# A change to a kernel

A Trainium2 kernel in Tile. Each change is traced through the code before it is run; then its result is given, and at the end why.

## The inputs

From the reference program:

~~~python
D_MODEL = 1024
BATCH = 1
SEQ = 1024
DEPTH = 1
CHUNK = 64
N_META = 16
Q_BLOCK = 128
EPS = 1e-6
MLA_HEADS = 8
MLA_Q_RANK = 384
MLA_KV_RANK = 256
MLA_NOPE = 128
MLA_ROPE = 64
MLA_V = 128
ROPE_HALF = MLA_ROPE // 2
ROPE_THETA = 10000.0
GLA_HEADS = 4
GLA_DK = D_MODEL // 2
GLA_DV = D_MODEL
GLA_HK = GLA_DK // GLA_HEADS
GLA_HV = GLA_DV // GLA_HEADS
GLA_GATE_RANK = 16
GLA_TAU = 16.0
GLA_CHUNK = 16
PEER_HEADS = 8
PEER_NKEYS = 128
PEER_EXPERTS = PEER_NKEYS * PEER_NKEYS
PEER_QDIM = 256
PEER_HALF = PEER_QDIM // 2
PEER_TOPK = 16
PEER_BLOCK = 16
SPLITS = (MLA_Q_RANK, MLA_KV_RANK, MLA_ROPE, GLA_DK, GLA_DK, GLA_DV, GLA_GATE_RANK, GLA_DV, D_MODEL, D_MODEL)
D_IN = MLA_Q_RANK + MLA_KV_RANK + MLA_ROPE + 2 * GLA_DK + GLA_DV + GLA_GATE_RANK + GLA_DV + 2 * D_MODEL
kernel_name = "hybrid_mla_gla_peer_meta_chunk_causal"
_drawn_inputs = setup_inputs
def setup_inputs(seed: int = 0) -> dict:
    key = jax.random.key(seed)
    ks = jax.random.split(key, 24)
    f32 = jnp.float32
    def nrm(k, shape, fan_in):
        return jax.random.normal(k, shape, f32) * (fan_in ** -0.5)
    def gain(k, shape):
        return 1.0 + 0.02 * jax.random.normal(k, shape, f32)
    return {
        "x": jax.random.normal(ks[0], (BATCH, SEQ, D_MODEL), f32),
        "meta": jax.random.normal(ks[1], (N_META, D_MODEL), f32),
        "norm_mix": gain(ks[2], (DEPTH, D_MODEL)),
        "w_in": nrm(ks[3], (DEPTH, D_MODEL, D_IN), D_MODEL),
        "mla_q_norm": gain(ks[4], (DEPTH, MLA_Q_RANK)),
        "mla_w_uq": nrm(ks[5], (DEPTH, MLA_Q_RANK, MLA_HEADS * (MLA_NOPE + MLA_ROPE)), MLA_Q_RANK),
        "mla_kv_norm": gain(ks[6], (DEPTH, MLA_KV_RANK)),
        "mla_w_ukv": nrm(ks[7], (DEPTH, MLA_KV_RANK, MLA_HEADS * (MLA_NOPE + MLA_V)), MLA_KV_RANK),
        "qn_nope": gain(ks[8], (DEPTH, MLA_NOPE)),
        "qn_pe": gain(ks[9], (DEPTH, MLA_ROPE)),
        "kn_nope": gain(ks[10], (DEPTH, MLA_NOPE)),
        "kn_pe": gain(ks[11], (DEPTH, MLA_ROPE)),
        "gla_w_a2": nrm(ks[12], (DEPTH, GLA_GATE_RANK, GLA_DK), GLA_GATE_RANK),
        "gla_b_a": 0.1 * jax.random.normal(ks[13], (DEPTH, GLA_DK), f32),
        "gla_norm": gain(ks[14], (DEPTH, GLA_HV)),
        "w_o_mla": nrm(ks[15], (DEPTH, MLA_HEADS * MLA_V, D_MODEL), MLA_HEADS * MLA_V),
        "w_o_gla": nrm(ks[16], (DEPTH, GLA_DV, D_MODEL), GLA_DV),
        "w_out": nrm(ks[17], (DEPTH, D_MODEL, D_MODEL), D_MODEL),
        "norm_ffn": gain(ks[18], (DEPTH, D_MODEL)),
        "peer_w_q": nrm(ks[19], (DEPTH, D_MODEL, PEER_HEADS * PEER_QDIM), D_MODEL),
        "peer_keys": nrm(ks[20], (DEPTH, 2, PEER_NKEYS, PEER_HALF), PEER_HALF),
        "peer_u": nrm(ks[21], (DEPTH, PEER_EXPERTS, D_MODEL), D_MODEL),
        "peer_v": nrm(ks[22], (DEPTH, PEER_EXPERTS, D_MODEL), PEER_HEADS),
    }
def setup_inputs(seed=0):
    import zlib
    import numpy as np
    out = dict(_drawn_inputs(seed))
    spreads = {}
    factors = {'mla_q_norm': 8.0,
     'mla_kv_norm': 7.638,
     'qn_nope': 8.0,
     'qn_pe': 8.0,
     'kn_nope': 8.0,
     'kn_pe': 8.0,
     'gla_norm': 30.12,
     'gla_b_a': 4.179,
     'norm_ffn': 8.0}
    for name, (base, spread) in spreads.items():
        noise = np.random.default_rng([zlib.crc32(name.encode()), seed]).standard_normal(out[name].shape)
        drawn = base * np.exp(spread * noise) if base else spread * noise
        out[name] = __import__('jax').numpy.asarray(drawn.astype(out[name].dtype))
    for name, factor in factors.items():
        out[name] = (out[name] * factor).astype(out[name].dtype)
    return out
~~~

## The kernel

This version passes the check below. Parts that the changes do not touch are left out, as marked.

~~~python
import math
from contextlib import ExitStack
import numpy as np
import concourse.bass as bass
import concourse.tile as tile
from concourse import mybir
from concourse.bass_utils import run_bass_kernel_spmd
F32 = mybir.dt.float32
F32R = mybir.dt.float32r
BF16 = mybir.dt.bfloat16
I32 = mybir.dt.int32
U32 = mybir.dt.uint32
AF = mybir.ActivationFunctionType
ALU = mybir.AluOpType
AX = mybir.AxisListType
PSUM = bass.MemoryType.PSUM
DRAM = bass.MemoryType.DRAM
P = 128
D = 1024
T = 1024
NM = 16
L = T + NM
NB = T // P
EPS = 1e-6
HA = 8
NC = D // P
GB = 4
GT = GB * P
TOPK = 16
NK = 128
LEVELS = (64, 32, 16, 8, 4, 2, 1)
NGB = 3
DB = list(range(GB, NB)) + list(range(NGB, GB))
ND = len(DB) * P
HD = ND // 2
EG = 4
NLEAD = 54
PACE, LAG = True, True
NAT, NCF, CFP = 6, 6, 0
WLP = 1.0
LEFT = 2
QP = 1
OHP = 3
NGF, NOG, PRV = 1, 2, 2
VL, FGB = 1, "fg"
BA = 2221
BB = 3221
BANKS = [dict(zip(("S", "tr", "mm", "pv"), map(int, str(x)))) for x in (BA, BB)]
NGA, NGR, F_MLA = 14, 14, 0.9
RA0, NRU, NLATE = 7, 22, 5
R_MLA, R_MIX, R_ROUTE, R_BUILD, R_DENSE = 0.0, 1.5, 0.6, 2.0, 3.0
class Layer:
    def __init__(self, tc, a):
        self.tc = tc
        self.nc = tc.nc
        self.a = a
        self.uid = 0
    def uname(self, s):
        self.uid += 1
        return f"{s}_{self.uid}"
    def t(self, pool, shape, dt, tag, bufs=None):
        return pool.tile(shape, dt, tag=tag, name=self.uname(tag), bufs=bufs)
    def split(self, hi, lo, src, eng=None):
        self.pace = self.nc.scalar.copy(hi, src)
        i = (eng or self.nc.vector).tensor_tensor(lo, src, hi.bitcast(F32), ALU.subtract)
        if eng is None:
            self.dve_last = i
    def mm3(self, ps, lh, ll, rh, rl, start, stop):
        mm = self.nc.tensor.matmul
        first = mm(ps, lh, rh, start=start, stop=False)
        mm(ps, lh, rl, start=False, stop=False)
        self.pe_last = mm(ps, ll, rh, start=False, stop=stop)
        return first
    def after(self, i, j, sync=False):
        cls = mybir.DependencyClass.Sync if sync else mybir.DependencyClass.NoSync
        self.tc.add_manual_dep(i.ins, j.ins.name, mybir.DependencyInfo(cls, mybir.DependencyReason.DATA), reason="pace of the gathers")
    def rstd(self, pool, ms, n, tag):
        nc = self.nc
        v = self.t(pool, [P, n], F32, tag + "v")
        nc.vector.tensor_scalar(v, ms, EPS, None, ALU.add)
        r = self.t(pool, [P, n], F32, tag + "r")
        nc.gpsimd.tensor_tensor(r, v, self.mhalf[:, :n], ALU.pow)
        return r
    def gather(self, out, table, idx):
        i = self.nc.gpsimd.indirect_dma_start(out=out, out_offset=None, in_=self.a[table], in_offset=bass.IndirectOffsetOnAxis(ap=idx, axis=0))
        if PACE:
            self.after(i, self.pace, True)
    def consts(self, const):
        nc, a = self.nc, self.a
        self.lmask = const.tile([P, len(LEVELS), 64], U32, name="lmask")
        self.dmask = const.tile([P, P], U32, name="dmask")
        self.glan = const.tile([P, 2], F32, name="glan")
        self.S = [const.tile([P, 256], F32, name=f"S{h}") for h in range(4)]
        self.A = const.tile([P, GB, P], F32, name="A")
        self.cz = [const.tile([P, 544], F32, name=f"cz{i}") for i in range(1)]
        self.keysT = const.tile([P, 2, NK], F32, name="keysT")
        self.iota = const.tile([P, NK], F32, name="iota")
        nc.sync.dma_start(self.lmask, a["lmask"])
        nc.sync.dma_start(self.dmask, a["dmask"])
        nc.sync.dma_start(self.glan, a["gla_norm"])
        nc.vector.tensor_scalar(self.glan, self.glan, 0.5, None, ALU.mult)
        nc.vector.memset(self.A, 0.0)
        for t in self.cz:
            nc.gpsimd.memset(t, 0.0)
        nc.sync.dma_start(self.keysT, a["keysT"])
        self.bcast_row(self.iota, a["iota"], NK)
    def row_norm(self, pool, small, xt, gain):
        nc = self.nc
        jk = self.t(pool, [P, D], BF16, self.nj, 1 if self.nj == "nj" else 2)
        ms = self.t(small, [P, 1], F32, "nms")
        nc.scalar.activation(jk, xt, AF.Square, scale=1.0 / 32.0, accum_out=ms)
        r = self.rstd(small, ms, 1, "n")
        nc.vector.scalar_tensor_tensor(xt, xt, r, gain, ALU.mult, ALU.mult)
        return xt
    def transpose_split(self, psum, n, hi, lo):
        nc = self.nc
        for h in range(2):
            ps = self.t(psum, [P, 4, P], F32, "tr")
            for j in range(4):
                c = 4 * h + j
                nc.tensor.transpose(ps[:, j], n[:, c * P:(c + 1) * P], self.ident)
            self.split(hi[:, 4 * h:4 * h + 4, :], lo[:, 4 * h:4 * h + 4, :], ps)
    def bcast_row(self, tile_, ap, n):
        self.nc.sync.dma_start(tile_, ap.partition_broadcast(P))
    def build(self, debug=None):
# ... lines 126 to 132 left out
        self.raws = {}
        self.picks = {}
        with ExitStack() as ctx:
            tc, nc, a = self.tc, self.nc, self.a
            const = self.pool(ctx, "const")
            self.ident = const.tile([P, P], F32, name="ident")
            nc.sync.dma_start(self.ident, a["ident"])
            self.mhalf = const.tile([P, 16], F32, name="mhalf")
            nc.vector.memset(self.mhalf, -0.5)
            self.ba = const.tile([P, 4], F32, name="ba")
            nc.sync.dma_start(self.ba, a["gla_b_a"])
            self.scan0 = const.tile([P, GT], BF16, name="scan0")
            nc.vector.memset(self.scan0, 1.0)
            nc.vector.memset(self.scan0.rearrange("p (c t) -> p c t", t=P)[:, :, 0:1], 0.0)
            dram = ctx.enter_context(tc.tile_pool(name="dram", bufs=1, space=DRAM))
            dt = lambda n, s: dram.tile(s, F32, name=n)
# ... lines 149 to 159 left out
            self.d_gab = dt("d_gab", [2, 2 * NC, P, GT])
            self.d_h = dt("d_h", [T, D])
            self.d_n2 = dt("d_n2", [T, D])
            self.d_act = dt("d_act", [NLEAD, P, ND])
            self.d_n2t = dt("d_n2t", [2, P, NC, ND - GT]) if ND > GT else None
# ... lines 165 to 167 left out
            with ExitStack() as c0:
                nA = self.pool(c0, "nA")
                self.nh = nA.tile([P, NC, GT], F32R, name="nhA")
                self.nl = nA.tile([P, NC, GT], F32R, name="nlA")
                self.nmh = nA.tile([P, NC, NM], F32R, name="nmh")
                self.nml = nA.tile([P, NC, NM], F32R, name="nml")
                self.nm = nA.tile([P, NC, NM], F32, name="nm")
                with ExitStack() as c:
                    self.mla(0, c)
                self.consts(const)
                self.gp = self.pool(ctx, "gath", side="right")
                with ExitStack() as c:
                    self.mix_pools(c)
                    self.mix(0)
                    self.run(self.out_proj(0))
                    self.run(self.norm_ffn(0))
                    if not NGF:
                        self.fetch_n(self.nh, self.nl)
                    keys = self.gate_keys()[NGF:NGR]
                    self.route(0, {hp: keys[hp - RA0:hp - RA0 + 1] if hp < 15 else keys[max(15 - RA0, 0):] for hp in range(RA0, 16)}, self.lead_gate)
                    self.tokens_last()
            self.G = self.gather_all(list(range(NGB)))
            self.rate = R_MLA
            with ExitStack() as c:
                self.mh = self.pool(c, "mh", 2)
                self.mla(1, c)
            self.accp = self.pool(ctx, "accp", space=PSUM, side="right")
            with ExitStack() as c0:
                self.pb = self.pool(c0, "pb")
                self.wp = self.pool(c0, "wB", 2, side="right")
                with ExitStack() as c:
                    self.arp = self.pool(c0, "arpB", 2)
                    with self.tc.high_priority(offset=2500):
                        self.load_n(c)
                    self.mix_pools(c)
                    self.rate = R_MIX
# ... lines 204 to 212 left out
    def pool(self, ctx, name, bufs=1, **k):
        return ctx.enter_context(self.tc.tile_pool(name=name, bufs=bufs, reuse_waits="tile", **k))
    def bg(self, n):
        self.owed += n
        while self.owed >= 1.0:
            self.owed -= 1.0
            if self.G is not None:
                next(self.G, None)
    def gate_keys(self):
        return [("w_ga", o) for o in range(NC)] + [("w_gb", o) for o in range(NC)]
    def raw_gate(self, g, i, nxt, bank, n, lag=False):
        wh, wl = self.weights(self.gate_keys()[i], nxt)
        ps = self.t(self.psum, [P, 512], F32, bank, n)
        for c in range(NC):
            s = slice(c * P, (c + 1) * P)
            main = self.pe_last
            first = self.mm3(ps, wh[:, s], wl[:, s], self.nh[:, c], self.nl[:, c], c == 0, c == NC - 1)
            if lag:
                self.after(first, main)
                self.pe_last = main
            if c % 2 == 1 and c < NC - 1:
                yield
        sg = self.t(self.wk, [P, GT], F32, "sg", 3)
        self.nc.scalar.copy(sg, ps)
        self.nc.sync.dma_start(self.d_gab[g, i], sg)
        yield
    def raw_gates(self, g, rng, last, bank, n, lag=False):
        keys = self.gate_keys()
        for i in rng:
            yield from self.raw_gate(g, i, keys[i + 1] if i + 1 in rng else last, bank, n, lag)
    def gate(self, g, i):
        sg = self.t(self.wk, [P, GT], F32, "sg", 3)
        self.nc.sync.dma_start(sg, self.d_gab[g, i])
        self.nc.scalar.activation(sg, sg, AF.Tanh, scale=0.5)
        return sg
    def beside(self, n):
        self.fowed += n
        while self.fowed >= 1.0:
            self.fowed -= 1.0
            if self.F is not None:
                next(self.F, None)
    def mla(self, grp, ctx):
        nc, a = self.nc, self.a
        self.grp = grp
        self.nkeys = NM + GT * (grp + 1)
        self.nj = "nj"
        first = self.pool(ctx, "mpk")
        self.pkh = first.tile([P, self.nkeys], F32R, name=f"pkh{grp}")
        self.pkl = first.tile([P, self.nkeys], F32R, name=f"pkl{grp}")
        self.gn = first.tile([P, 2], F32, name=f"gn{grp}")
        self.mrow = first.tile([1, P], BF16, name=f"mrow{grp}")
        self.mone = first.tile([1, 64], BF16, name=f"mone{grp}")
        keep = self.pool(ctx, "mkeep")
        self.cqh = keep.tile([P, 3, GT], F32R, name=f"cqh{grp}")
        self.cql = keep.tile([P, 3, GT], F32R, name=f"cql{grp}")
        nck = NM + GT if grp == 0 else GT
        self.ckh = keep.tile([P, 2, nck], F32R, name=f"ckh{grp}")
        self.ckl = keep.tile([P, 2, nck], F32R, name=f"ckl{grp}")
        self.qtab = keep.tile([P, GB, 2, 64], F32, name=f"qtab{grp}")
        nc.vector.memset(self.mrow, 0.0)
        nc.vector.memset(self.mrow[:, 0:64], -1e30)
        nc.vector.memset(self.mone, 1.0)
        self.wq, self.wkv, self.q, self.kv, self.fp, self.wraw = {}, {}, {}, {}, {}, {}
        if grp == 0:
            nc.sync.dma_start(self.gn[:, 0:1], a["qn_nope"])
            nc.sync.dma_start(self.gn[:, 1:2], a["kn_nope"])
            self.mwr = self.pool(ctx, "mwr", 1)
            with ExitStack() as c:
                self.psum = self.pool(c, "lpsum", 2, space=PSUM)
                self.mla_latents(c)
        else:
            lat = self.d_lat.bitcast(F32R)
            loads = [(self.ckh, lat[:, 6:8]), (self.ckl, lat[:, 8:10]), (self.cqh, lat[:, 0:3]), (self.cql, lat[:, 3:6]),
                     (self.pkh, self.d_pk[0].bitcast(F32R)), (self.pkl, self.d_pk[1].bitcast(F32R))]
            prev = None
            for to, src in loads:
                prev, old = nc.gpsimd.dma_start(to, src), prev
                if old is not None:
                    self.after(prev, old)
            self.mla_ready = prev
            nc.sync.dma_start(self.gn[:, 0:1], a["qn_nope"])
            nc.sync.dma_start(self.gn[:, 1:2], a["kn_nope"])
            gpe = keep.tile([P, 64], F32, name="gpeB")
            self.bcast_row(gpe, a["qn_pe"], 64)
            nc.sync.dma_start(self.qtab, a["rtab"][:, GB:NB])
            nc.gpsimd.tensor_tensor(self.qtab, self.qtab, gpe[:, None, None, :].broadcast_to([P, GB, 2, 64]), ALU.mult)
        self.psum = self.pool(ctx, "mpsum", 2, space=PSUM)
        self.mw0 = self.pool(ctx, "mw0", 2, **(dict(side="right") if grp else {}))
        if grp:
            self.mwr = self.mw0
        self.load_wkv(0)
        self.load_wq(0)
        if grp == 0:
            self.wk = self.wp = self.pool(ctx, "fw", 2)
            self.F = self.raw_gates(0, range(NGA), None, FGB, BANKS[0].get(FGB, 1), True)
            self.fowed = 0.0
        with ExitStack() as c:
            self.mla_heads(c)
            if grp == 0:
                self.run(self.F)
                self.F = None
    def rope(self, pool, y, tab, out, n, dup):
        nc = self.nc
        t1 = self.t(pool, [P, n, 64], F32, "rp1")
        t2 = self.t(pool, [P, n, 64], F32, "rp2")
        cb = tab[:, 0:1, :].broadcast_to([P, n, 64])
        nc.vector.tensor_tensor(t1, y, cb, ALU.mult)
        for (d0, s0) in ((0, 32), (32, 0)):
            sb = tab[:, 1:2, s0:s0 + 32].broadcast_to([P, n, 32])
            nc.vector.tensor_tensor(t2[:, :, d0:d0 + 32], y[:, :, s0:s0 + 32], sb, ALU.mult)
        nc.vector.tensor_tensor(out, t1[:, :, None, :].broadcast_to([P, n, dup, 64]),
                                t2[:, :, None, :].broadcast_to([P, n, dup, 64]), ALU.add)
    def mla_latents(self, ctx):
        tc, nc, a = self.tc, self.nc, self.a
        small, psum = self.small, self.psum
        wk = self.pool(ctx, "wcw", 2)
        wp = self.pool(ctx, "wc")
        gain = wp.tile([P, D], F32, name="gmix")
        gq = wp.tile([P, 384], F32, name="gq")
        gkv = wp.tile([P, 256], F32, name="gkv")
        gpe = wp.tile([P, 2, 64], F32, name="gpe")
        rtab = wp.tile([P, NB + 1, 2, 64], F32, name="rtab")
        ktab = wp.tile([P, NB + 1, 2, 64], F32, name="ktab")
        wch = wp.tile([P, NC, 720], F32R, name="wch")
        wcl = wp.tile([P, NC, 720], F32R, name="wcl")
        xt, nt, ps, lat = {}, {}, {}, {}
        order = [NB] + list(range(NB))
        def load(b):
            xt[b] = self.t(wk, [P, D], F32, "xt", 3)
            if b == NB:
                nc.vector.memset(xt[b], 0.0)
                nc.sync.dma_start(xt[b][:NM], a["meta"])
            else:
                nc.sync.dma_start(xt[b], a["x"][b * P:(b + 1) * P, :])
        def norm(b):
            self.row_norm(wk, small, xt[b], gain)
# ... lines 349 to 363 left out
        def proj(b):
            nh, nl = nt.pop(b)
            p = ps[b] = [None if b == NB else self.t(psum, [P, 512], F32, "L", 4), self.t(psum, [P, 512], F32, "L", 4)]
            for c in range(NC):
                for i, (c0, w) in enumerate(((0, 384), (384, 336))):
                    if b == NB and i == 0:
                        continue
                    self.mm3(p[i][:, :w], nh[:, c], nl[:, c], wch[:, c, c0:c0 + w], wcl[:, c, c0:c0 + w], c == 0, c == NC - 1)
# ... lines 372 to 503 left out
    def merge(self, main, fill):
        main, fill = list(main), list(fill)
        n, k = max(len(main), 1), len(fill)
        for i in range(n):
            if main:
                main[i]()
            for x in fill[i * k // n:(i + 1) * k // n]:
                x()
            self.bg(self.rate)
            self.beside(F_MLA)
    def fill_proj(self, it, bank="mm"):
        (self.q_proj if it[0] == "q" else self.kv_proj)(*it[1:], bank)
    def fill_post(self, it):
        (self.q_post if it[0] == "q" else self.kv_post)(*it[1:])
    def fill_steps(self, items, bank):
        n = 2
        for k in range(len(items) + n):
            if k < len(items):
                self.fill_proj(items[k], bank)
            if k >= n:
                self.fill_post(items[k - n])
    def raw_wq(self, hp):
        raw = self.t(self.mwr, [P, 3, 384], F32, "wqr", 1)
        self.nc.sync.dma_start(raw, self.a["w_uq"][hp])
        return raw
    def raw_wkv(self, h):
        raw = self.t(self.mwr, [P, 2, 256], F32, "wkr", 1)
        self.nc.sync.dma_start(raw, self.a["w_ukv"][h])
        return raw
    def load_wq(self, hp):
        nc, wk = self.nc, self.mw0
        raw = self.wraw.pop(("q", hp), None) or self.raw_wq(hp)
        wh = self.t(wk, [P, 3, 384], F32R, "wqh", 1)
        wl = self.t(wk, [P, 3, 384], F32R, "wql", 1)
        self.split(wh, wl, raw, nc.gpsimd if self.grp == 0 or hp else None)
        self.wq[hp] = wh, wl
    def pair_tiles(self, hp):
        qh = self.t(self.mh, [P, 2, GT], F32R, "qh")
        ql = self.t(self.mh, [P, 2, GT], F32R, "ql")
        qp = self.t(self.mh, [P, 2, GT], F32R, "qp")
        self.q[hp] = qh, ql, qp
    def load_wkv(self, h):
        nc, wk = self.nc, self.mw0
        raw = self.wraw.pop(("kv", h), None) or self.raw_wkv(h)
        wh = self.t(wk, [P, 2, 256], F32R, "wkh")
        wl = self.t(wk, [P, 2, 256], F32R, "wkl")
        self.split(wh, wl, raw, nc.gpsimd if self.grp == 0 or h else None)
        self.wkv[h] = wh, wl
# ... lines 552 to 565 left out
        nc, wk, small = self.nc, self.mw, self.small
        wh, wl = self.wkv[h]
        kh, kl, vh, vl = self.kv[h]
        nb, rows = (1, NM) if b == NB else (2, P)
# ... lines 570 to 573 left out
        vb = b + 1 if b < NB else 0
# ... lines 575 to 597 left out
        nb, rows = (1, NM) if b == NB else (2, P)
# ... lines 599 to 612 left out
        nc, wk, small = self.nc, self.mw, self.small
# ... lines 614 to 648 left out
    def scores(self, h, g):
        nc, wk, small = self.nc, self.mw, self.small
# ... lines 651 to 653 left out
        scale = 192.0 ** -0.5
        pn, steps = {}, []
        def piece(b, st, k0):
            qs = slice((b - GB * self.grp) * P, (b - GB * self.grp + 1) * P)
            E = NM + P * (b + 1)
# ... lines 659 to 704 left out
    def mix_pools(self, ctx):
        if self.grp == 0:
            self.g1 = self.pool(ctx, "yA")
        self.psum = self.pool(ctx, "gpsum", 2, space=PSUM)
        self.wk = self.pool(ctx, "gw", 2)
        if self.grp == 0:
            self.arp = self.pool(ctx, "arpA", 2)
        if self.grp == 0:
            self.wp = self.wk
        self.nj = "gt"
        with self.tc.high_priority(offset=400):
            self.ya = self.load_ya(self.grp)
    def load_n(self, ctx):
        nc = self.nc
        self.g1 = self.pool(ctx, "g1")
        self.y_tiles()
        self.nh = self.t(self.g1, [P, NC, GT], F32R, "nh")
        self.nl = self.t(self.g1, [P, NC, GT], F32R, "nl")
        self.fetch_n(self.nh, self.nl)
    def fetch_n(self, nh, nl):
        nc = self.nc
        for i, x in enumerate((nh, nl)):
            for b in range(GB):
                nc.gpsimd.dma_start(x[:, :, b * P:(b + 1) * P], self.d_n[i, b].rearrange("p (c t) -> p c t", t=P).bitcast(F32R))
    def values(self, h, g, pn):
        nc, wk = self.nc, self.mw
        kh, kl, vh, vl = self.kv[h]
        nkb = 2 * g + 3
        last = nkb - 1
        st = {}
        def turn(kc):
            if kc == 0:
                st["y"] = self.t(self.psum, [P, 512], F32, "pv", BANKS[self.grp]["pv"])
            tp = self.t(self.psum, [P, 2, 2, P], F32, "tr", BANKS[self.grp]["tr"])
            th = self.t(wk, [P, 2, 2, P], F32R, "th", VL + 1)
            tl = self.t(wk, [P, 2, 2, P], F32R, "tl", VL + 1)
            kbs = [kb for kb in (kc, kc + 1) if kb < nkb]
            for j, kb in enumerate(kbs):
                rows = NM if kb == 0 else P
                k0 = 0 if kb == 0 else NM + (kb - 1) * P
                for i in range(2):
                    if kb - 1 <= 2 * g + i:
                        nc.tensor.transpose(tp[:rows, j, i], pn[i][:, k0:k0 + rows], self.ident)
            if kc == 0:
                self.split(th[:NM, 0], tl[:NM, 0], tp[:NM, 0])
                self.split(th[:, 1], tl[:, 1], tp[:, 1])
            elif len(kbs) == 1:
                self.split(th[:, 0, 1], tl[:, 0, 1], tp[:, 0, 1])
            else:
                self.split(th, tl, tp)
            st[kc] = kbs, th, tl
# ... lines 756 to 782 left out
    def run(self, gen):
        for _ in gen:
            pass
    def weave(self, main, fill, ratio):
        acc = 0.0
        for _ in main:
            acc += ratio
            while acc >= 1.0:
                acc -= 1.0
                next(fill, None)
    def weights(self, key, nxt=None):
        def fetch(k):
            ap = self.a[k[0]]
            for i in k[1:]:
                ap = ap[i]
            raw = self.t(self.wp, [P, D], F32, "wr")
            self.nc.sync.dma_start(raw, ap)
            wh = self.t(self.wp, [P, D], F32R, "wh")
            wl = self.t(self.wp, [P, D], F32R, "wl")
            self.nwl += self.wlp
            on_pool = self.G is None or self.nwl >= 1.0
            self.nwl -= float(self.nwl >= 1.0)
            self.split(wh, wl, raw, self.nc.gpsimd if on_pool else None)
            self.pref[k] = wh, wl
            self.raws[k] = raw
        if key not in self.pref:
            fetch(key)
        r = self.pref.pop(key)
        self.raw = self.raws.pop(key)
        if nxt and nxt not in self.pref:
            fetch(nxt)
        self.bg(self.rate)
        return r
    def colproj(self, key, rh, rl, n, nxt=None, parts=1):
        wh, wl = self.weights(key, nxt)
        ps = self.t(self.psum, [P, 512], F32, "mm", 5)
        for t in range(0, n, n // parts):
            ts = slice(t, t + n // parts)
            for c in range(NC):
                s = slice(c * P, (c + 1) * P)
                self.mm3(ps[:, ts], wh[:, s], wl[:, s], rh[:, c, ts], rl[:, c, ts], c == 0, c == NC - 1)
        return ps, wh, wl
    def mix(self, g):
        nc = self.nc
        st = [{} for _ in range(4)]
# ... lines 828 to 845 left out
    def y_tiles(self):
        self.ya = [self.t(self.g1, [P, NC, GT], F32R, x) for x in ("yh", "yl")]
        return self.ya
    def load_ya(self, g):
        nc = self.nc
        t0 = g * GT
        yh, yl = self.ya if g else self.y_tiles()
        for h in range(2):
            cs = slice(4 * h, 4 * h + 4)
            nc.gpsimd.dma_start(yh[:, cs], self.d_yah[cs, :, t0:t0 + GT].rearrange("c p t -> p c t").bitcast(F32R))
            nc.gpsimd.dma_start(yl[:, cs], self.d_yal[cs, :, t0:t0 + GT].rearrange("c p t -> p c t").bitcast(F32R))
        return yh, yl
    def branch_a(self, g, yh, yl):
        nc = self.nc
        t0 = g * GT
        for o in range(NC):
            sg = self.gate(g, o)
            po, _, _ = self.colproj(("w_oa", o), yh, yl, GT, ("w_oa", o + 1) if o + 1 < NC else ("w_gq", 1))
            nc.vector.scalar_tensor_tensor(sg, sg, 1.0, po, ALU.add, ALU.mult)
            nc.sync.dma_start(self.d_mix[o, :, t0:t0 + GT], sg)
            yield
# ... lines 867 to 883 left out
    def gla_logs(self, g):
# ... lines 885 to 888 left out
        for meta in range(1 - g, -1, -1):
# ... lines 890 to 907 left out
            nc.sync.dma_start(dst, z)
    def gla_proj(self, g, h, st, last):
        nc = self.nc
        t0 = g * GT
# ... lines 912 to 918 left out
        ps, _, _ = self.colproj(("w_gq", h), nh, nl, GT, ("w_gk", h))
        nc.scalar.activation(q, ps, AF.Copy, scale=128.0 ** -0.5)
        yield
        ps, _, _ = self.colproj(("w_gk", h), nh, nl, GT, ("w_gv", h, 0))
# ... lines 923 to 933 left out
        for what, nxt in (("w_gv", ("w_gg", h, 0)), ("w_gg", last)):
# ... lines 935 to 958 left out
    def gla_inner(self, g, h, st):
# ... lines 960 to 963 left out
        S, A = self.S[h], self.A
# ... lines 965 to 986 left out
        ee = [e, self.t(self.wk, [P, GT], F32, "ma", 1)]
        def scale(li, f):
            s = LEVELS[li]
            e = ee[li % 2]
            n = GT // (2 * s)
            hv = lambda x: x.rearrange("p (n u s) -> p n u s", u=2, s=s)
            ref = hv(bc)[:, :, 0:1, s - 1:s].rearrange("p n u s -> p n (u s)")
            e2 = e.rearrange("p (n w) -> p n w", w=2 * s)
            nc.vector.tensor_tensor(e2, bc.rearrange("p (n w) -> p n w", w=2 * s), ref.broadcast_to([P, n, 2 * s]), ALU.subtract)
            nc.scalar.activation(hv(f)[:, :, 0], hv(e)[:, :, 0], AF.Exp, scale=-1.0)
            nc.scalar.activation(hv(f)[:, :, 1], hv(e)[:, :, 1], AF.Exp)
            nc.vector.tensor_tensor(hv(f)[:, :, 0], hv(f)[:, :, 0], hv(k)[:, :, 0], ALU.mult)
            nc.vector.tensor_tensor(hv(f)[:, :, 1], hv(f)[:, :, 1], hv(q)[:, :, 1], ALU.mult)
        def multiply(li, f):
            s = LEVELS[li]
            hv = lambda x: x.rearrange("p (n u s) -> p n u s", u=2, s=s)
            pa = self.t(self.psum, [P, GB, 64], F32, "mm", 5)
            for c in range(GB):
                cs = slice(c * P, (c + 1) * P)
                nc.tensor.matmul(pa[:, c], f[:, cs], hv(f[:, cs])[:, :, 1], start=True, stop=True)
            nb = 64 // s
            Av = A.rearrange("p c (n u s) -> p c n u s", u=2, s=s)[:, :, :, 1]
            mk = self.lmask[:, li].rearrange("p (n s) -> p n s", s=s)
            nc.vector.copy_predicated(Av, mk[:, None].broadcast_to([P, GB, nb, s]), pa.rearrange("p c (n s) -> p c n s", s=s))
# ... lines 1011 to 1026 left out
        pt = self.t(self.psum, [P, GB, P], F32, "tr")
# ... lines 1028 to 1062 left out
        for half in range(2):
# ... lines 1064 to 1097 left out
    def top16(self, sets, sc):
        nc = self.nc
        for v, ov, oi in sets:
            nc.vector.max(ov[:, 0:8], v)
        for j, (v, ov, oi) in enumerate(sets):
            nc.vector.match_replace(sc[:, j], ov[:, 0:8], v, -3.0e38)
        for j, (v, ov, oi) in enumerate(sets):
            nc.vector.max(ov[:, 8:16], sc[:, j])
        for v, ov, oi in sets:
            nc.vector.max_index(oi[:, 0:8], ov[:, 0:8], v)
        for j, (v, ov, oi) in enumerate(sets):
            nc.vector.max_index(oi[:, 8:16], ov[:, 8:16], sc[:, j])
    def route(self, g, fill, step):
        nc, a = self.nc, self.a
        nh, nl = self.n2
        pk = []
        pool = self.gp if g == 0 else self.pb
        for b in range(GB):
# ... lines 1116 to 1118 left out
            else:
                d["ij"] = self.t(pool, [P, 2, 8, 16], F32, "ij", GB if g else GB - NGB)
            pk.append(d)
            self.picks[g * GB + b] = d
        rt = self.t(self.g1, [P, 4096], F32, "yl")
        self.r_oh = [rt[:, 512 * i:512 * i + 512].rearrange("p (w i j) -> p w i j", w=2, j=16) for i in range(3)]
        self.r_sc = rt[:, 1536:2560].rearrange("p (n k) -> p n k", k=NK), rt[:, 2560:3008].rearrange("p (n k) -> p n k", k=112)
        rs = self.t(self.g1, [P, 4096], F32, "yh")
        w5 = lambda x, n: x.rearrange("p (a b c d) -> p a b c d", a=n, b=GB, c=2)
        self.r_cand = rs[:, 0:448].rearrange("p (b k) -> p b k", b=GB)
        self.r_tv = w5(rs[:, 448:576], 1)[:, 0]
# ... lines 1130 to 1132 left out
        r_qs = [rt[:, 3072 + 512 * i:3584 + 512 * i] for i in range(2)]
        def work(keys, last):
            for k, nxt in zip(keys, keys[1:] + [last]):
                step(k, nxt)
        def keyscores(s, p):
            ps = self.t(self.psum, [P, GB, NK], F32, "mm", 5)
            for b in range(GB):
                nc.tensor.matmul(ps[:, b], r_qs[p][:, b * P:(b + 1) * P], self.keysT[:, p], start=True, stop=True)
            nc.scalar.copy(s[:, :, p], ps)
        for h in range(8):
            s = self.t(self.wk, [P, GB, 2, NK], F32, "gt", 2)
            for p in range(2):
                hp = 2 * h + p
                extra = fill.get(hp, [])
                after = ("w_q", hp + 1) if hp < 15 else None
                nxt = (extra + [after])[0]
                pq, _, _ = self.colproj(("w_q", hp), nh, nl, GT, nxt, 2 if hp < QP else 1)
                qs = r_qs[p]
                nc.scalar.copy(qs, pq)
                if p == 1:
                    keyscores(s, 0)
                if hp < 15:
                    work(extra, after)
                else:
                    tail = extra
# ... lines 1158 to 1165 left out
    def tokens_last(self):
        nc = self.nc
        if ND > GT:
            for i, x in enumerate(self.n2):
                nc.sync.dma_start(self.d_n2t[i], x[:, :, NGB * P:].bitcast(F32))
        for b in range(NGB):
            pk = self.picks[b]
            ids = self.t(self.gp, [P, 8, 16], I32, "ids", NGB)
            nc.vector.tensor_copy(ids, pk["idi"])
            pk["idi"] = ids
            idf = self.t(self.wk, [P, P], F32, "ab", 1)
            nc.vector.tensor_copy(idf, pk["idi"].rearrange("p h k -> p (h k)"))
            pt = self.t(self.psum, [P, 512], F32, "tr")
            nc.tensor.transpose(pt[:, 0:P], idf, self.ident)
            pk["idT"] = self.t(self.gp, [P, P], I32, "idT", NGB)
            nc.vector.tensor_copy(pk["idT"], pt[:, 0:P])
    def gather_all(self, blks):
        us = {b: self.gather_u(b) for b in blks}
        yield from us[blks[0]]
        for i, b in enumerate(blks):
            u = us[blks[i + 1]] if i + 1 < len(blks) else iter(())
            for _ in self.gather_v(b):
                yield
                if next(u, 0) is None:
                    yield
            yield from u
    def pick(self, pk, h, s):
        nc = self.nc
        tv, cand, ab = self.r_tv, self.r_cand, self.r_ab
        tf, abf = self.r_tf[:, h % 2], self.r_abf[h % 2]
        ti = self.t(self.wk, [P, GB, 2, 16], U32, "ti", 1)
        bp = self.t(self.wk, [P, GB, 16], U32, "bp", 1)
        self.top16([(s[:, b, p], tv[:, b, p], ti[:, b, p]) for b in range(GB) for p in range(2)], self.r_sc[0])
        for b in range(GB):
            c0 = cand[:, b, 0:64].rearrange("p (i j) -> p i j", j=16)
            c1 = cand[:, b, 64:112].rearrange("p (i j) -> p i j", j=4)
            nc.vector.tensor_tensor(c0, tv[:, b, 0, 0:4, None].broadcast_to([P, 4, 16]), tv[:, b, 1, None, :].broadcast_to([P, 4, 16]), ALU.add)
            nc.vector.tensor_tensor(c1, tv[:, b, 0, 4:16, None].broadcast_to([P, 12, 4]), tv[:, b, 1, None, 0:4].broadcast_to([P, 12, 4]), ALU.add)
        nc.vector.tensor_copy(tf, ti)
        self.top16([(cand[:, b], pk[b]["gate"][:, h], bp[:, b]) for b in range(GB)], self.r_sc[1])
        nc.vector.tensor_scalar(ab[:, 0, :, 0], bp, 4, None, ALU.logical_shift_right)
        nc.vector.tensor_scalar(ab[:, 0, :, 1], bp, 15, None, ALU.bitwise_and)
        nc.vector.tensor_scalar(ab[:, 1, :, 0], bp, 2, None, ALU.logical_shift_right)
        nc.vector.tensor_scalar(ab[:, 1, :, 1], bp, 3, None, ALU.bitwise_and)
        nc.vector.tensor_copy(abf, ab)
        hi = self.t(self.wk, [P, GB, 16], U32, "hi", 1)
        nc.vector.tensor_scalar(hi, abf[:, 0, :, 0], 4.0, None, ALU.is_ge)
        nc.vector.tensor_scalar(abf[:, 1, :, 0], abf[:, 1, :, 0], -12.0, None, ALU.add)
        nc.vector.copy_predicated(abf[:, 0], hi[:, :, None, :].broadcast_to([P, GB, 2, 16]), abf[:, 1])
        return tf, abf
    def decode(self, pk, h, tf, abf):
        nc = self.nc
        for b in range(GB):
            oh = self.r_oh[(GB * h + b) % 3]
            eng = nc.gpsimd if b % 4 < OHP else nc.vector
            nc.vector.tensor_tensor(oh, abf[:, 0, b, :, :, None].broadcast_to([P, 2, 16, 16]), self.iota[:, None, None, 0:16].broadcast_to([P, 2, 16, 16]), ALU.is_equal)
            eng.tensor_tensor(oh, oh, tf[:, b, :, None, :].broadcast_to([P, 2, 16, 16]), ALU.mult)
            ij = pk[b]["ij"][:, :, h] if "ij" in pk[b] else self.t(self.wk, [P, 2, 16], F32, "ij2", 2)
            nc.vector.tensor_reduce(out=ij, in_=oh, axis=AX.X, op=ALU.add)
            if "idi" in pk[b]:
                nc.vector.scalar_tensor_tensor(pk[b]["idi"][:, h], ij[:, 0], float(NK), ij[:, 1], ALU.mult, ALU.add)
    def gate_of(self, pk):
        nc = self.nc
        gate = pk["gate"]
        m = self.t(self.sm, [P, 8], F32, "gmax", 2)
        nc.vector.tensor_copy(m, gate[:, :, 0])
        nc.vector.tensor_tensor(gate, gate, m[:, :, None].broadcast_to([P, 8, 16]), ALU.subtract)
        nc.scalar.activation(gate, gate, AF.Exp)
        gs = self.t(self.sm, [P, 8], F32, "gsum", 2)
        nc.vector.tensor_reduce(out=gs, in_=gate, axis=AX.X, op=ALU.add)
        nc.vector.reciprocal(gs, gs)
        nc.vector.tensor_tensor(gate, gate, gs[:, :, None].broadcast_to([P, 8, 16]), ALU.mult)
    def gather_u(self, blk):
        nc, a = self.nc, self.a
        pk = self.picks[blk]
        n2 = self.t(self.gp, [P, D], F32, "n2b", 1)
        nc.sync.dma_start(n2, self.d_n2[blk * P:(blk + 1) * P])
        act = pk["act"] = self.t(self.gp, [P, P], F32, "act", 1)
        idv = pk["idi"].rearrange("p h k -> p (h k)")
        last = None
        for j in range(P + 1):
            if j < P:
                u = self.t(self.gp, [P, D], F32, "ub", 2)
                self.gather(u, "u", idv[:, j:j + 1])
            if last is not None:
                i = nc.vector.tensor_tensor_reduce(out=last, in0=last, in1=n2, op0=ALU.mult, op1=ALU.add, scale=1.0, scalar=0.0, accum_out=act[:, j - 1:j])
                if LAG:
                    self.after(i, self.dve_last)
            last = u
            if j < P:
                yield
    def gather_v(self, blk):
        nc, a = self.nc, self.a
        pk = self.picks[blk]
        act, idT = pk["act"], pk["idT"]
        nc.scalar.activation(act, act, AF.Gelu)
        nc.vector.tensor_tensor(act, act, pk["gate"].rearrange("p h k -> p (h k)"), ALU.mult)
        pt = self.t(self.accp, [P, 512], F32, "acc", 1)
        nc.tensor.transpose(pt[:, 0:P], act, self.ident)
        ct = self.t(self.gp, [P, P], F32, "ct", 1)
        nc.scalar.copy(ct, pt[:, 0:P])
        z = self.cz[0]
        for s in range(2):
            acc = self.t(self.accp, [P, 512], F32, "acc", 1)
            last = None
            for i in range(33):
                if i < 32:
                    vs = []
                    for g in range(2):
                        tok = 64 * s + 32 * g + i
                        vt = self.t(self.gp, [P, D], F32, "vb", 4)
                        self.gather(vt, "v", idT[:, tok:tok + 1])
                        vs.append(vt)
                        if g == 0:
                            yield
                if last is not None:
                    k = i - 1
                    if k % 8 == 0:
                        nc.vector.tensor_copy(z[:, 31:31 + 512].rearrange("p (i g m) -> p i g m", g=2, m=32)[:, :, :, 0],
                                              ct.rearrange("p (s g j i) -> p s j i g", s=2, g=2, j=4)[:, s, k // 8])
                    for g in range(2):
                        st = 32 * (2 * (k % 8) + g) + 31 - k
                        for half in range(2):
                            c = 32 * (2 * g + half)
                            m = nc.tensor.matmul(acc[c:c + 32], z[:, st:st + 32], last[g][:, half * 512:(half + 1) * 512], start=(k == 0), stop=(k == 31))
                            if LAG:
                                self.after(m, self.pe_last)
                last = vs
                if i < 32:
                    yield
            ho = self.t(self.gp, [P, D], F32, "ub", 2)[:, 0:512]
            part = [(slice(32 * (2 * g + h), 32 * (2 * g + h) + 32), slice(blk * P + 64 * s + 32 * g, blk * P + 64 * s + 32 * g + 32), slice(512 * h, 512 * h + 512)) for g in range(2) for h in range(2)]
            for pp, rows, cols in part:
                nc.sync.dma_start(ho[pp], self.d_h[rows, cols])
            nc.vector.tensor_tensor(ho, ho, acc, ALU.add)
            for pp, rows, cols in part:
                nc.sync.dma_start(a["out"][rows, cols], ho[pp])
    def u_stage(self, e, nxt, at, behind=None):
        n2h, n2l = self.n2
        wh, wl = self.weights(("uT", e), nxt)
        for k in range(2):
            ts = slice(k * HD, (k + 1) * HD)
            ps = self.t(self.psum, [P, 512], F32, "tr")
            for c in range(NC):
                s = slice(c * P, (c + 1) * P)
                first = self.mm3(ps[:, :HD], wh[:, s], wl[:, s], n2h[:, c, ts], n2l[:, c, ts], c == 0, c == NC - 1)
                if c == 0 and behind is not None:
                    self.after(first, behind)
            self.nc.scalar.activation(at[:, ts], ps[:, :HD], AF.Gelu)
    def lead_gate(self, key, nxt):
        self.run(self.raw_gate(1, self.gate_keys().index(key), nxt, "tr", 2))
    def lead_u(self, key, nxt):
        e = key[1]
        if e % 6 == 0:
            self.leads = self.t(self.g1, [P, 6, ND], F32, "nl" if e % 12 else "nh", 1)
        at = self.leads[:, e % 6]
        self.u_stage(e, nxt, at)
        self.nc.sync.dma_start(self.d_act[e], at)
    def dense(self, ctx):
        nc, a = self.nc, self.a
        self.psum = self.pool(ctx, "dpsum", 2, space=PSUM)
        self.wk = self.pool(ctx, "dw", 2)
        ng = NK // EG
        ndb = len(DB)
        acts, coefs = {}, {}
        def gates(q):
            gt = gbuf[:, q % 2]
            nc.sync.dma_start(gt.rearrange("p b e t -> p b (e t)"), self.d_gate[:, :, q * EG * 32:(q + 1) * EG * 32])
        def load_act(e):
            if e < NLEAD:
                acts[e] = self.t(self.wk, [P, ND], F32, "at", NAT)
                nc.sync.dma_start(acts[e], self.d_act[e])
        def coef(q, j):
            cf = coefs[q, j] = self.t(self.wk, [P, 2, ND], F32R, "cf", NCF)
            at = acts.pop(q * EG + j)
            at3 = at.rearrange("p (b t) -> p b t", t=32)
            (nc.gpsimd if j < CFP else nc.vector).tensor_tensor(at3, at3, gbuf[:, q % 2, :, j], ALU.mult)
            self.split(cf[:, 0], cf[:, 1], at)
        def v_stage(q, half):
            ps = [self.t(self.psum, [P, 512], F32, "mm", 5) for _ in range(ndb)]
            for i in range(EG // 2):
                key = ("vb", q * EG // 2 + i, half)
                wh, wl = self.weights(key, order.get(key))
                for j in range(2):
                    e = 2 * i + j
                    cf = coefs[q, e]
                    s = slice(j * 512, (j + 1) * 512)
                    for b in range(ndb):
                        ts = slice(b * P, (b + 1) * P)
                        self.mm3(ps[b], cf[:, 0, ts], cf[:, 1, ts], wh[:, s], wl[:, s], e == 0, e == EG - 1)
            for b in range(ndb):
                o = acc[:, b, half * 512:(half + 1) * 512]
                nc.vector.tensor_tensor(o, ps[b], o, ALU.add)
        seq = [("u", e) for e in range(NRU, NLEAD)]
# ... lines 1360 to 1371 left out
        def lead():
            for x in seq[:nlead]:
                at = self.t(self.wk, [P, ND], F32, "at", NAT)
                self.u_stage(x[1], order.get(("uT", x[1])), at, self.gm_last if x[1] >= NLEAD - NLATE else None)
                nc.sync.dma_start(self.d_act[x[1]], at)
                done[0] += 1
                yield
# ... lines 1379 to 1382 left out
        acc = self.t(self.wk, [P, ndb, D], F32, "big")
# ... lines 1384 to 1421 left out
        for d, blk in sorted(enumerate(DB), key=lambda x: x[1]):
# ... lines 1423 to 1427 left out
            nc.tensor.transpose(pt[:, 2], pk["gate"].rearrange("p h k -> p (h k)"), self.ident)
# ... lines 1429 to 1484 left out
    blk = lambda m, n: c(m.reshape(NC, P, -1, n).transpose(2, 1, 0, 3).reshape(-1, P, NC * n))
    o["w_gq"] = blk(w[:, 704:1216], P)
    o["w_gk"] = blk(w[:, 1216:1728], P)
    row = lambda m: c(m.reshape(2, 4, P, 4, 256).transpose(3, 0, 2, 1, 4).reshape(4, 2, P, 1024))
# ... lines 1489 to 1516 left out
def kernel(**inputs):
    import concourse.bacc as bacc
    arrays = host(inputs)
    nc = bacc.Bacc("TRN2", target_bir_lowering=False, num_devices=1)
    a = {n: nc.dram_tensor(f"in_{n}", v.shape, mybir.dt.from_np(v.dtype), kind="ExternalInput").ap() for n, v in arrays.items()}
    a["out"] = nc.dram_tensor("out", (T, D), F32, kind="ExternalOutput").ap()
    with tile.TileContext(nc, schedule_with_timeline_sim=True) as tc:
        Layer(tc, a).build()
    r = run_bass_kernel_spmd(nc, [{f"in_{n}": v for n, v in arrays.items()}], core_ids=[0])
    return r.results[0]["out"].reshape(1, T, D)
~~~

## The check

Each version is built for the chip and then run in the instruction-level simulator with its race detector on. The run must end, and the outputs must be finite and agree with the reference within bounds. A version can fail by a data race, a semaphore race, a deadlock, NaN or inf, wrong values, a read of memory that it has not written, or a refusal by the build. The simulator fills memory that was never written with NaN and refuses most reads of bytes that still belong to an earlier tile. Tile gives a tile its slot at its first write; tiles of one tag take their slots in the order in which the code first writes them, while other ready work may be reordered; a deadlock over slots is found when the kernel is built. The race detector takes semaphore waits and drains, with what follows from them, as order. Queue order serves between TensorE's matmuls and transposes, except in the row-tile case below; on another engine it does not order a compute instruction's write after an earlier compute instruction's read, whatever the distance. It also counts as data races, when nothing orders them, two engines on one PSUM bank and 32-partition quadrant, reads included; two matmuls from different row tiles of one tiling mode into one bank and quadrant; and two Pool instructions in which different Q7 cores both read or both write the same 16 partitions, the cores being counted from each operand's start partition. A wait on an engine's compute instruction covers its earlier compute instructions. Most reads of SBUF or PSUM bytes last written under another tensor's name are refused, padding included.

## Change 1, to the kernel above

~~~diff
--- before.py
+++ after.py
@@ -30,6 +30,7 @@
 NK = 128
 LEVELS = (64, 32, 16, 8, 4, 2, 1)
 NGB = 3
+NROW = 6
 DB = list(range(GB, NB)) + list(range(NGB, GB))
 ND = len(DB) * P
 HD = ND // 2
@@ -92,7 +93,6 @@
         self.glan = const.tile([P, 2], F32, name="glan")
         self.S = [const.tile([P, 256], F32, name=f"S{h}") for h in range(4)]
         self.A = const.tile([P, GB, P], F32, name="A")
-        self.cz = [const.tile([P, 544], F32, name=f"cz{i}") for i in range(1)]
         self.keysT = const.tile([P, 2, NK], F32, name="keysT")
         self.iota = const.tile([P, NK], F32, name="iota")
         nc.sync.dma_start(self.lmask, a["lmask"])
@@ -100,8 +100,6 @@
         nc.sync.dma_start(self.glan, a["gla_norm"])
         nc.vector.tensor_scalar(self.glan, self.glan, 0.5, None, ALU.mult)
         nc.vector.memset(self.A, 0.0)
-        for t in self.cz:
-            nc.gpsimd.memset(t, 0.0)
         nc.sync.dma_start(self.keysT, a["keysT"])
         self.bcast_row(self.iota, a["iota"], NK)
     def row_norm(self, pool, small, xt, gain):
@@ -191,7 +189,6 @@
             with ExitStack() as c:
                 self.mh = self.pool(c, "mh", 2)
                 self.mla(1, c)
-            self.accp = self.pool(ctx, "accp", space=PSUM, side="right")
             with ExitStack() as c0:
                 self.pb = self.pool(c0, "pb")
                 self.wp = self.pool(c0, "wB", 2, side="right")
@@ -1173,22 +1170,51 @@
             ids = self.t(self.gp, [P, 8, 16], I32, "ids", NGB)
             nc.vector.tensor_copy(ids, pk["idi"])
             pk["idi"] = ids
-            idf = self.t(self.wk, [P, P], F32, "ab", 1)
-            nc.vector.tensor_copy(idf, pk["idi"].rearrange("p h k -> p (h k)"))
-            pt = self.t(self.psum, [P, 512], F32, "tr")
-            nc.tensor.transpose(pt[:, 0:P], idf, self.ident)
-            pk["idT"] = self.t(self.gp, [P, P], I32, "idT", NGB)
-            nc.vector.tensor_copy(pk["idT"], pt[:, 0:P])
     def gather_all(self, blks):
-        us = {b: self.gather_u(b) for b in blks}
-        yield from us[blks[0]]
-        for i, b in enumerate(blks):
-            u = us[blks[i + 1]] if i + 1 < len(blks) else iter(())
-            for _ in self.gather_v(b):
-                yield
-                if next(u, 0) is None:
+        nc = self.nc
+        units = [(b, h) for b in blks for h in range(8)]
+        queue, held = [], {}
+        lag = lambda i: self.after(i, self.dve_last) if LAG else None
+        def turn(depth):
+            while len(queue) > depth:
+                queue.pop(0)()
+        def start(b):
+            n2 = self.t(self.gp, [P, D], F32, "n2b", 1)
+            nc.sync.dma_start(n2, self.d_n2[b * P:(b + 1) * P])
+            acc = self.t(self.gp, [P, D], F32, "acc", 1)
+            nc.sync.dma_start(acc, self.d_h[b * P:(b + 1) * P])
+            held[b] = n2, acc
+        def dot(b, c, u):
+            h, k = c // 16, c % 16
+            if k == 0:
+                held[b, h] = self.t(self.gp, [P, 2, 16], F32, "act", 3)
+            act = held[b, h]
+            lag(nc.vector.tensor_tensor_reduce(out=u, in0=u, in1=held[b][0], op0=ALU.mult, op1=ALU.add, scale=1.0, scalar=0.0, accum_out=act[:, 0, k:k + 1]))
+            if k == 15:
+                nc.scalar.activation(act[:, 1], act[:, 0], AF.Gelu)
+        def add(b, c, v):
+            h, k = c // 16, c % 16
+            act, acc = held[b, h], held[b][1]
+            if k == 0:
+                nc.vector.tensor_tensor(act[:, 1], act[:, 1], self.picks[b]["gate"][:, h], ALU.mult)
+            lag(nc.vector.scalar_tensor_tensor(acc, v, act[:, 1, k:k + 1], acc, ALU.mult, ALU.add))
+            if c == P - 1:
+                nc.sync.dma_start(self.a["out"][b * P:(b + 1) * P], acc)
+        for n in range(len(units) + 1):
+            for k in range(16):
+                for what, table, i in ((dot, "u", n), (add, "v", n - 1)):
+                    if not 0 <= i < len(units):
+                        continue
+                    b, h = units[i]
+                    c = 16 * h + k
+                    if what is dot and c == 0:
+                        start(b)
+                    row = self.t(self.gp, [P, D], F32, "row", NROW)
+                    self.gather(row, table, self.picks[b]["idi"].rearrange("p h k -> p (h k)")[:, c:c + 1])
+                    queue.append(lambda what=what, b=b, c=c, row=row: what(b, c, row))
+                    turn(NROW - 2)
                     yield
-            yield from u
+        turn(0)
     def pick(self, pk, h, s):
         nc = self.nc
         tv, cand, ab = self.r_tv, self.r_cand, self.r_ab
@@ -1235,71 +1261,6 @@
         nc.vector.tensor_reduce(out=gs, in_=gate, axis=AX.X, op=ALU.add)
         nc.vector.reciprocal(gs, gs)
         nc.vector.tensor_tensor(gate, gate, gs[:, :, None].broadcast_to([P, 8, 16]), ALU.mult)
-    def gather_u(self, blk):
-        nc, a = self.nc, self.a
-        pk = self.picks[blk]
-        n2 = self.t(self.gp, [P, D], F32, "n2b", 1)
-        nc.sync.dma_start(n2, self.d_n2[blk * P:(blk + 1) * P])
-        act = pk["act"] = self.t(self.gp, [P, P], F32, "act", 1)
-        idv = pk["idi"].rearrange("p h k -> p (h k)")
-        last = None
-        for j in range(P + 1):
-            if j < P:
-                u = self.t(self.gp, [P, D], F32, "ub", 2)
-                self.gather(u, "u", idv[:, j:j + 1])
-            if last is not None:
-                i = nc.vector.tensor_tensor_reduce(out=last, in0=last, in1=n2, op0=ALU.mult, op1=ALU.add, scale=1.0, scalar=0.0, accum_out=act[:, j - 1:j])
-                if LAG:
-                    self.after(i, self.dve_last)
-            last = u
-            if j < P:
-                yield
-    def gather_v(self, blk):
-        nc, a = self.nc, self.a
-        pk = self.picks[blk]
-        act, idT = pk["act"], pk["idT"]
-        nc.scalar.activation(act, act, AF.Gelu)
-        nc.vector.tensor_tensor(act, act, pk["gate"].rearrange("p h k -> p (h k)"), ALU.mult)
-        pt = self.t(self.accp, [P, 512], F32, "acc", 1)
-        nc.tensor.transpose(pt[:, 0:P], act, self.ident)
-        ct = self.t(self.gp, [P, P], F32, "ct", 1)
-        nc.scalar.copy(ct, pt[:, 0:P])
-        z = self.cz[0]
-        for s in range(2):
-            acc = self.t(self.accp, [P, 512], F32, "acc", 1)
-            last = None
-            for i in range(33):
-                if i < 32:
-                    vs = []
-                    for g in range(2):
-                        tok = 64 * s + 32 * g + i
-                        vt = self.t(self.gp, [P, D], F32, "vb", 4)
-                        self.gather(vt, "v", idT[:, tok:tok + 1])
-                        vs.append(vt)
-                        if g == 0:
-                            yield
-                if last is not None:
-                    k = i - 1
-                    if k % 8 == 0:
-                        nc.vector.tensor_copy(z[:, 31:31 + 512].rearrange("p (i g m) -> p i g m", g=2, m=32)[:, :, :, 0],
-                                              ct.rearrange("p (s g j i) -> p s j i g", s=2, g=2, j=4)[:, s, k // 8])
-                    for g in range(2):
-                        st = 32 * (2 * (k % 8) + g) + 31 - k
-                        for half in range(2):
-                            c = 32 * (2 * g + half)
-                            m = nc.tensor.matmul(acc[c:c + 32], z[:, st:st + 32], last[g][:, half * 512:(half + 1) * 512], start=(k == 0), stop=(k == 31))
-                            if LAG:
-                                self.after(m, self.pe_last)
-                last = vs
-                if i < 32:
-                    yield
-            ho = self.t(self.gp, [P, D], F32, "ub", 2)[:, 0:512]
-            part = [(slice(32 * (2 * g + h), 32 * (2 * g + h) + 32), slice(blk * P + 64 * s + 32 * g, blk * P + 64 * s + 32 * g + 32), slice(512 * h, 512 * h + 512)) for g in range(2) for h in range(2)]
-            for pp, rows, cols in part:
-                nc.sync.dma_start(ho[pp], self.d_h[rows, cols])
-            nc.vector.tensor_tensor(ho, ho, acc, ALU.add)
-            for pp, rows, cols in part:
-                nc.sync.dma_start(a["out"][rows, cols], ho[pp])
     def u_stage(self, e, nxt, at, behind=None):
         n2h, n2l = self.n2
         wh, wl = self.weights(("uT", e), nxt)
~~~

### Trace

1. Hunks in order.
- `NROW = 6` is new.
- `cz` (544 F32, pool `const`) and its Pool memset go.
- The PSUM pool `accp` (tag `acc`, one bank) goes.
- `tokens_last` loses `idf` (`ab`), a PE transpose into a `tr` tile, and `idT`.
- `gather_all` is rewritten. Its tags in `gp` are `n2b` x1, `acc` [P,1024] x1, `act` [P,2,16] x3 and `row` [P,1024] x6. DVE does `dot` and `add`, ScalarE the Gelu, SP the loads and the store.
- `gather_u` and `gather_v` go, with tags `ub`, `vb`, `ct` and their matmuls.

2. Removed names. `self.cz`, `self.accp` and `idT` have printed readers only inside the removed `gather_v`. Parts of build, dense and route are left out, so a use there cannot be excluded. With `dense` taking `tr` 2 and `mm` 5, the removed `acc` bank made 8; removal leaves 7. PSUM only shrinks.

3. SBUF. Removed from `gp`: `ub` 2 x 4096, `vb` 4 x 4096, `act` 512, `ct` 512, `idT` 3 x 512 = 27136. Added: `row` 6 x 4096, `acc` 4096, `act` 3 x 128 = 29056. Growth is 1920 bytes. `const` loses 544 x 4 = 2176. Both pools live together from `consts` on, so the sum falls by 256 bytes per partition. The full total cannot be formed, but no growth is added.

4. Count of turns. There are 24 units. n=0 yields 16 times, n=1..23 yield 32 each (736), n=24 yields 16: 768. The old code gave 3 x (128 + 128) = 768. Work after the last yield existed before too (the last matmuls and the stores), so the generator had to be exhausted then; the exhausting call is in left-out lines. `turn(0)` is reached by the same exhaustion.

5. Row slots, first trips. At n=0, k=0, row 0 is gathered and queued, and `turn(4)` pops nothing. Rows 1, 2, 3 follow. Row 4 makes the queue length 5, so `dot` of row 0 is emitted. Row 5 emits row 1. Row 6 needs row 0's slot, whose only reader is already coded. In general row r needs no reader later than that of r-6, and readers up to r-5 are coded. Six slots suffice, with no wait on a later consumer of the same tag.

6. Closures: do they capture changing loop variables? `lambda what=what, b=b, c=c, row=row` binds all four at creation. `held` is read at execution by key. Closed.

7. `act` slots. Unit n's tile is first written by `dot` k=0 and last read by `add` k=15, queued in round n+1. Unit n+2's first `dot` is queued after it, in FIFO order. At most two are live in three slots. Integer keys `b` and tuple keys `(b, h)` do not collide in `held`.

8. Is every `act` element written before it is read? The sixteen `accum_out=act[:, 0, k:k + 1]` writes fill row 0; at k=15 Gelu reads those 16 and writes all 16 of `act[:, 1]`. Then `add` at k=0 multiplies row 1 by the gate, and only afterwards reads `act[:, 1, k:k + 1]`. For unit 0, Gelu comes with c=15 and the first `add` is queued behind it. Nothing unwritten is read.

9. Same-engine chain. The gate product is followed at once by an STT taking its result as pointer scalar; each `add` reads `acc` written by the previous `add`, 16 times in round 24 with no `dot` between. The Trainium skill's Vector page says the DRAIN does not make such a read safe and a semaphore is needed. Every operand here is a Tile tile with ordinary access patterns, outside a critical section, so Tile tracks the read-after-write and emits the wait. `after(i, self.dve_last)` only adds an edge. The in-place `acc` is elementwise with identical output and input patterns, so there is no shifted overlap.

10. Block change, n=8 (b=1). Before it the queue is [dot(0,126), add(0,110), dot(0,127), add(0,111)]. `start(1)` emits loads of new `n2b` and `acc`, each with one slot, while block 0's old tiles still have readers coded later. Is this a cycle? New `n2b` waits for dot(0,127), which needs its already gathered row, the old `n2b` and its `act`. None needs a block 1 tile. It can finish, so the load can start.

11. New `acc` waits for add(0,112)..add(0,127) and the store to `out`. Round 8 queues dot(1,0), add(0,112), ..., dot(1,15), add(0,127). The dots need new `n2b`, not new `acc`. Row slots circulate, since dots and old adds both complete. The first user of new `acc` is add(1,0), queued in round 9 after add(0,127). So old adds, store, load of `acc`, add(1,0) form a chain and not a loop.

12. Can the blocked SP load hold the queue ahead of the store to `out`? Both go on SP and the load is coded first. The slot is given at the first write, and other ready work may be reordered, so the load is placed after the store. Foreground SP DMAs pass it likewise. The `after` edges tie old adds to foreground splits coded meanwhile; those splits have no printed need of `acc`. The load reads `d_h` rows 128..255, while group 1 concerns rows 512 on; its writer is left out, and no printed line overlaps. No printed line forms a loop.

13. Could the early `acc` load pass the writer of `d_h`? `norm_ffn(0)` and `out_proj(0)` are coded before `gather_all` is created, and `d_h` is a Tile DRAM tile, so the read waits for them. The writes to `out` cover rows 0..383, once per block; `DB` begins with blocks 4..7 and adds 3. Disjoint.

14. Indices and gather. `idi` is replaced by the I32 `ids` copy in `gp`, and `[:, c:c + 1]` is the form the old u gather used. Destination `row` is [P, 1024] F32. Its release covers the DVE reader, so a new gather does not write early. For token p and choice c the same index serves `u` and `v`, hence no transpose is needed.

15. Values. out[p] = h[p] + sum over c of gelu(u[idx]·n2) · gate[p,c] · v[idx], all F32. c = 16h + k matches `gate[:, h]` and element k. The gate is now read after about 17 turns rather than 128; `gate_of`'s call is in left-out lines, but the old generator never called it either, and `route(0)` precedes it. Summation order changes only rounding. The residual is loaded once and added once.

16. Operand rules. DVE, ScalarE and SP touch SBUF only, with all tiles from partition 0, so no two-quadrant pair arises. `dot` has the old operands. `copy_predicated` and the remaining PE paths are untouched. Pool loses one memset and gains nothing but gathers in equal number. The waits removed include those of the PSUM `acc`, `z` and `ct`, which no longer exist.

17. Weighing. No fault was found in slots, values or order. The riskiest access is the first write of new `acc` in `start(b)`, coded before block b-1's last sixteen adds. It is closed by the FIFO `queue.pop(0)()`, which needs new `acc` only at add(b,0), after add(b-1,127). The remaining risk is a build-time slot deadlock through left-out lines. The forecast is a pass.

Verdict before the run: it passes the check (chance of passing: 80 in 100).

### Result

The version passed the check. It also gave the right result on a Trainium2 chip.

## Why change 1 passed

A near version was refused by the build:

~~~text
ValueError: Not enough space for pool "dw" with 85 kb per partition, max_allocated=0 in MemoryType.SB. There was 84.96875 kb per partition left
  Pool allocated at kernel.py:211
  line 1481, in kernel: Layer(tc, a).build()
  line 133, in build: with ExitStack() as ctx:
~~~

From that version to this one:

~~~diff
--- before.py
+++ after.py
@@ -1184,15 +1184,19 @@
             acc = self.t(self.gp, [P, D], F32, "acc", 1)
             nc.sync.dma_start(acc, self.d_h[b * P:(b + 1) * P])
-            held[b] = n2, acc, self.t(self.gp, [P, 2, P], F32, "act", 2)
+            held[b] = n2, acc
         def dot(b, c, u):
-            n2, _, act = held[b]
-            lag(nc.vector.tensor_tensor_reduce(out=u, in0=u, in1=n2, op0=ALU.mult, op1=ALU.add, scale=1.0, scalar=0.0, accum_out=act[:, 0, c:c + 1]))
-            if c % 16 == 15:
-                nc.scalar.activation(act[:, 1, c - 15:c + 1], act[:, 0, c - 15:c + 1], AF.Gelu)
+            h, k = c // 16, c % 16
+            if k == 0:
+                held[b, h] = self.t(self.gp, [P, 2, 16], F32, "act", 3)
+            act = held[b, h]
+            lag(nc.vector.tensor_tensor_reduce(out=u, in0=u, in1=held[b][0], op0=ALU.mult, op1=ALU.add, scale=1.0, scalar=0.0, accum_out=act[:, 0, k:k + 1]))
+            if k == 15:
+                nc.scalar.activation(act[:, 1], act[:, 0], AF.Gelu)
         def add(b, c, v):
-            _, acc, act = held[b]
-            if c % 16 == 0:
-                nc.vector.tensor_tensor(act[:, 1, c:c + 16], act[:, 1, c:c + 16], self.picks[b]["gate"][:, c // 16], ALU.mult)
-            lag(nc.vector.scalar_tensor_tensor(acc, v, act[:, 1, c:c + 1], acc, ALU.mult, ALU.add))
+            h, k = c // 16, c % 16
+            act, acc = held[b, h], held[b][1]
+            if k == 0:
+                nc.vector.tensor_tensor(act[:, 1], act[:, 1], self.picks[b]["gate"][:, h], ALU.mult)
+            lag(nc.vector.scalar_tensor_tensor(acc, v, act[:, 1, k:k + 1], acc, ALU.mult, ALU.add))
             if c == P - 1:
                 nc.sync.dma_start(self.a["out"][b * P:(b + 1) * P], acc)
~~~

The tightest place was SBUF space, since pool `gp` stays open on `ctx` until `dense` opens `dw`. The change takes 27136 bytes out of `gp` (`ub`, `vb`, `act`, `ct`, `idT`). It adds 29056: six `row` and one `acc` of 4096 each, and `act` 3 x 128. That is 1920 more, while dropping `cz` frees 2176 in `const`, so the sum falls by 256 bytes per partition.

The line that keeps this is `held[b, h] = self.t(self.gp, [P, 2, 16], F32, "act", 3)`, 384 bytes. The near version held `[P, 2, P]` in 2 slots, 2048 bytes, which makes the sum 1408 larger than before the change. Its message says `dw` needs 85 kb with 84.96875 left, 32 bytes short. The 1664 bytes saved would leave 1632 spare, taking the message's figures as exact. The deciding rule, that a pool must fit in what the open pools leave, comes from the message.

Three slots are enough. The queue is first in, first out, so unit n's last `add` is coded before unit n+2's first `dot`. Rows also circulate: `turn(NROW - 2)` leaves four uses pending, so the reader of the row six back is always coded.

The trace in hindsight. The forecast was right. Step 3 decided it: its 27136, 29056, 1920, 2176 and 256 all recount, and the near version's refusal shows how little room there was. Step 17 still ranked the `acc` reload as the riskiest access and did not name space.

One figure is false. Step 15 says the gate is read "after about 17 turns"; the first `add` is queued after 17 yields, but with four uses pending it is coded after 21. The conclusion stands.

Steps 2, 4, 12, 13 and 15 leaned partly on left-out lines, and step 12 also on the scheduler moving the store ahead of the blocked load. The pass settles the doubts about a slot deadlock and exhaustion of the generator.

To carry over. When a change swaps tiles in a pool that stays open until a later large pool, add up bytes times slots for every tag removed and added, with tiles dropped from other open pools. Then check that a shortened tile's slot count still covers its live units.
